# A change to a kernel

A Trainium2 kernel in raw Bass. Each change is traced through the code before it is run; then its result is given, and at the end why.

## The inputs

From the reference program:

~~~python
D_MODEL = 1024
BATCH = 1
SEQ = 2048
DEPTH = 1
DEC_BATCH = 8
DEC_SEQ = 8
PAST_LEN = 4096
PAGE_SIZE = 128
SSM_WIDTH = D_MODEL // 2
SSM_GROUP = 16
N_SSM_GROUPS = SSM_WIDTH // SSM_GROUP
SSM_STATE = 64
ATTN_WIDTH = D_MODEL - SSM_WIDTH
HEAD_DIM = 64
N_HEADS = ATTN_WIDTH // HEAD_DIM
N_KV_HEADS = 2
GQA = N_HEADS // N_KV_HEADS
KV_WIDTH = N_KV_HEADS * HEAD_DIM
IN_WIDTH = SSM_WIDTH + ATTN_WIDTH + 2 * KV_WIDTH
WINDOW = 128
BLOCK = 128
NUM_BUCKETS = 32
MAX_DISTANCE = 128
N_EXPERT_GROUPS = 4
EXPERTS_PER_GROUP = 4
N_EXPERTS = N_EXPERT_GROUPS * EXPERTS_PER_GROUP
TOP_K = 2
D_EXPERT = 256
N_MOD = 6
EPS = 1e-6
NEG_INF = -1e30
kernel_name = "hymba_s5_swa_sink_hmoe_decode_step"
~~~

The reference program's inputs, by name, type and shape:

~~~text
x_prompt: float32 [1, 2048, 1024]
x_sample: float32 [8, 8, 1024]
cache_k: float32 [1, 8, 128, 2, 64]
cache_v: float32 [1, 8, 128, 2, 64]
state_ssm_re: float32 [1, 8, 32, 64]
state_ssm_im: float32 [1, 8, 32, 64]
c_prompt: float32 [1, 1024]
c_sample: float32 [8, 1024]
rel_bias_table: float32 [32, 8]
w_ada: float32 [1, 1024, 6144]
b_ada: float32 [1, 6144]
g_pre_mix: float32 [1, 1024]
g_post_mix: float32 [1, 1024]
g_pre_ffn: float32 [1, 1024]
g_post_ffn: float32 [1, 1024]
w_in: float32 [1, 1024, 1280]
ssm_lam_re: float32 [1, 32, 64]
ssm_lam_im: float32 [1, 32, 64]
ssm_log_dt: float32 [1, 32]
ssm_b_re: float32 [1, 32, 64, 16]
ssm_b_im: float32 [1, 32, 64, 16]
ssm_c_re: float32 [1, 32, 16, 64]
ssm_c_im: float32 [1, 32, 16, 64]
ssm_d: float32 [1, 512]
w_glu: float32 [1, 512, 512]
b_glu: float32 [1, 512]
attn_sinks: float32 [1, 8]
g_ssm_out: float32 [1, 512]
g_attn_out: float32 [1, 512]
w_out: float32 [1, 1024, 1024]
w_group_router: float32 [1, 1024, 4]
b_group_router: float32 [1, 4]
w_expert_router: float32 [1, 1024, 4, 4]
b_expert_router: float32 [1, 4, 4]
w_exp_gate: float32 [1, 16, 1024, 256]
w_exp_up: float32 [1, 16, 1024, 256]
w_exp_down: float32 [1, 16, 256, 1024]
~~~

## The kernel

This version passes the check below. Parts that the changes do not touch are left out, as marked.

~~~python
import math
from contextlib import ExitStack
import numpy as np
import concourse.bass as bass
from concourse import mybir
F32 = mybir.dt.float32
F32R = mybir.dt.float32r
BF16 = mybir.dt.bfloat16
I32 = mybir.dt.int32
U32 = mybir.dt.uint32
ALU = mybir.AluOpType
ACT = mybir.ActivationFunctionType
AX = mybir.AxisListType
P = 128
D = 1024
KD = D // P
# ... lines 17 to 30 left out
WIN = 128
NBUCKET = 32
NH, NKV, GQ = 8, 2, 4
NE, EPG, NEG_ = 16, 4, 4
# ... lines 35 to 37 left out
class Semaphores:
# ... lines 39 to 42 left out
    def get(self, name):
        self.held.append(self.nc.alloc_semaphore(name=name))
# ... lines 45 to 58 left out
    def sb(self, name, shape, dt=F32):
        return self.stack.enter_context(self.nc.sbuf_tensor(f"{self.tag}_{name}", shape, dt))
# ... lines 61 to 66 left out
class Routing:
    def place(self, nc, area, at):
        self.area, self.at = area, at
# ... lines 70 to 75 left out
    def constants(self, s):
        self.first_gu = [s.sem(f"first_gu{e}") for e in range(NSL)]
        self.x2_stored, self.hn_stored = s.sem("x2_stored"), s.sem("hn_stored")
        self.rc, self.before = (s.stack.enter_context(s.nc.sbuf_tensor(f"route_{n}", [P, w], F32, side="right")) for n, w in (("rc", RCW), ("before", P)))
# ... lines 80 to 85 left out
class Steps:
    def __init__(self, eng, sem):
        self.eng, self.sem, self.base, self.n = eng, sem, 0, 0
    def then(self, ins):
        ins.then_inc(self.sem, 1)
        self.n += 1
        self.eng.wait_ge(self.sem, self.base + self.n)
    def mark(self, ins):
        ins.then_inc(self.sem, 1)
        self.n += 1
# ... lines 96 to 124 left out
def front(nc, T, top, cT):
    with Stage(nc, top, "fr") as s:
# ... lines 127 to 149 left out
        ident, junk = s.sb("ident", [P, P]), s.sb("junk", [P, D], BF16)
# ... lines 151 to 164 left out
        ps_t, ps_m, ps_x = s.ps("ps_t", [P, 2, 512]), s.ps("ps_m", [P, 3, 512]), s.ps("ps_x", [P, 3, 512])
# ... lines 166 to 176 left out
        squared, meaned, rooted, rstd_ready = (s.sem(n) for n in ("squared", "meaned", "rooted", "rstd"))
        hn_ready, t_done, moved_a, moved_v = s.sem("hn_ready"), s.sem("t_done"), s.sem("moved_a"), s.sem("moved_v")
        mm_done, out_a, out_v = s.sem("mm_done"), s.sem("out_a"), s.sem("out_v")
        reduced, sins, step, pstep, e_ready, singles = (s.sem(n) for n in ("reduced", "sins", "step", "pstep", "e_ready", "singles"))
# ... lines 181 to 276 left out
        def _(pool):
# ... lines 278 to 284 left out
            for h in range(2):
                at = 64 + 32 * h
# ... lines 287 to 536 left out
        def _(dve):
# ... lines 538 to 540 left out
            def ts(out, a, s1, s2, o1, o2):
                then(vec.tensor_scalar(out, a, s1, s2, o1, o2))
            def tt(out, a, b, op):
                then(vec.tensor_tensor(out, a, b, op))
# ... lines 545 to 568 left out
            def move(t):
                for h in range(2):
                    part = slice(4 * h, 4 * h + 4)
# ... lines 572 to 823 left out
        self.tab, self.neg, self.hot = s.sb("tab", [NBUCKET + 1, NH]), s.sb("neg", [NBUCKET + 1, COPIES, NH]), s.sb("hot", [NBUCKET + 1, BW])
# ... lines 825 to 849 left out
        sb = held.sb
        self.ident, self.sink, self.bias = sb("ident", [P, P]), sb("sink", [P, NH]), sb("bias", [P, NH, 2 * WIN])
# ... lines 852 to 872 left out
        sb = s.sb
        self.fin, self.fins, self.mod = sb("fin", [NG, P]), sb("fins", [P, 2, P]), sb("mod", [P, 2, 512])
# ... lines 875 to 892 left out
        for r, part in enumerate(("re", "im")):
# ... lines 894 to 901 left out
def s5(nc, T, top, cT, first, proj_stored):
    with Stage(nc, top, "s5") as s:
        ident, swap = first.ident, s.sb("swap", [P, P])
        res = first.results = ScanResults(s, first.scan_stored)
        u, us, y, ys, fin, fins, mod = res.u, res.us, res.y, res.ys, res.fin, res.fins, res.mod
# ... lines 907 to 921 left out
        states, y_done, yT_ready, y_flipped, y_out = (s.sem(n) for n in ("states", "y_done", "yT_ready", "y_flipped", "y_out"))
        turned, added, g_ready, a_ready, b_ready, h_ready = (s.sem(n) for n in ("turned", "added", "g_ready", "a_ready", "b_ready", "h_ready"))
# ... lines 924 to 996 left out
        def _(act):
            C = nc.scalar.activation
# ... lines 999 to 1191 left out
RG = 32
PIECES = 4
class MixingWeights:
    def __init__(self, held, plan):
        sb = held.sb
        self.w_rt, self.b_rt = sb("w_rt", [P, KD, RG]), sb("b_rt", [P, NR])
        self.b_glu, self.g_s, self.g_a = sb("b_glu", [P, SW]), sb("g_s", [P, SW]), sb("g_a", [P, AW])
        self.mod = sb("mod", [P, 2, 3, D])
        at = -(-held.nc.sbuf_base // 32) * 32
# ... lines 1201 to 1209 left out
        sb = held.sb
        self.y, self.at, self.z2 = sb("y", [P, 2, SW]), sb("at", [P, 2, AW]), sb("z2", [P, 2, SW])
# ... lines 1212 to 1258 left out
        sb = s.sb
# ... lines 1260 to 1263 left out
def attention(nc, T, top, mw, first, early, staging):
# ... lines 1265 to 1267 left out
    with Stage(nc, top, "at") as s:
        ident, bias, sink, qk = first.ident, first.bias, first.sink, first.qk
# ... lines 1270 to 1283 left out
        ps_s, ps_q, ps_t, ps_o = s.ps("ps_s", [P, 4, 512]), s.ps("ps_q", [P, 512]), s.ps("ps_t", [P, 2, 512]), s.ps("ps_o", [P, 512])
# ... lines 1285 to 1422 left out
        def _(dve):
# ... lines 1424 to 1431 left out
            def minima(p, half):
# ... lines 1433 to 1443 left out
                else:
                    k0 = WIN * blocks_of(ORDER[p])[0]
                    dve.wait_ge(sunk, 1)
                    for h in HEADS[half]:
                        at = h % 2 * 2 * WIN
# ... lines 1449 to 1518 left out
        def _(pe):
# ... lines 1520 to 1550 left out
            def scores(p, half):
# ... lines 1552 to 1562 left out
                else:
                    t = ORDER[p]
                    k0 = WIN * blocks_of(t)[0]
                    for g in range(2):
                        for kv in range(NKV):
                            rows, h = slice(kv * HD, (kv + 1) * HD), kv * GQ + 2 * half + g
                            at = g * 2 * WIN
# ... lines 1570 to 1572 left out
            def turn(p, half):
# ... lines 1574 to 1583 left out
                else:
                    for n, h in enumerate(HEADS[half]):
                        for k in blocks_of(ORDER[p]):
                            at = (n % 2 * 2 + k) * P
# ... lines 1588 to 1645 left out
def mixing(nc, T, top, m, lg, plan, ident):
    with Stage(nc, top, "mx") as s:
        w_rt, b_glu, g_s, g_a, mod = m.w_rt, m.b_glu, m.g_s, m.g_a, m.mod
        y, at, x = m.y, m.at, s.sb("x", [P, 2, D])
# ... lines 1650 to 1659 left out
        ps_t, ps_g, ps_m, ps_z = s.ps("ps_t", [P, 2, 512]), s.ps("ps_g", [P, 512]), s.ps("ps_m", [P, 2, D]), s.ps("ps_z", [P, 512])
# ... lines 1661 to 1663 left out
        S = {n: s.sem(n) for n in names}
        blk = s.block()
        HALF = NPT // 2
        LAST = NT - 1
# ... lines 1668 to 1673 left out
        def run(eng, step, pairs=HALF - 1):
# ... lines 1675 to 1749 left out
        def _(pool):
            nc.gpsimd.memset(half[:, :], -0.5).then_inc(S["halved"], 1)
            pool.wait_ge(S["halved"], 1)
            def power(u, src, col, n, scales, part, ready):
                pool.wait_ge(S[src], u.t + 1)
                pool.sem_inc(S["passed"], 1)
                a = st[:, u.par, :]
                for m, c in enumerate(scales):
                    last = nc.gpsimd.tensor_scalar(a[:, col + m:col + m + 1], a[:, col + m:col + m + 1], c, EPS, ALU.mult, ALU.add)
                    last.then_inc(S[part], 1)
                pool.wait_ge(S[part], u.t * len(scales) + len(scales))
# ... lines 1761 to 1775 left out
        def _(act):
# ... lines 1777 to 1783 left out
            def square_attn(u):
                A(j4[:, :], at[:, u.par, :], ACT.Square, accum_out=st[:, u.par, 5:6]).then_inc(S["ss5"], 1)
# ... lines 1786 to 1832 left out
            for n in ("sq_ready", "th1_ready"):
                act.sem_inc(S[n], 2)
# ... lines 1835 to 1842 left out
            end = Tile(0, LAST)
            act.dma_start(x2v[:, LAST:LAST + 1, :], x[:, end.par, :].unsqueeze(1)).then_inc(plan.x2_stored, 16)
            act.wait_ge(S["hn_ready"], NT)
            act.dma_start(hnv[:, LAST:LAST + 1, :], hn[:, end.par, :].unsqueeze(1)).then_inc(plan.hn_stored, 16)
# ... lines 1847 to 1850 left out
        def _(dve):
# ... lines 1852 to 1860 left out
            def move_z(u, hi=zT[:, :, :], lo=z_lo[:, :, :]):
                dve.wait_ge(S["z_hi"], u.t + 1)
                vec.tensor_tensor(lo, ps_z[:, :].rearrange("p (k n) -> p k n", k=4), hi.bitcast(F32), ALU.subtract).then_inc(S["z_moved"], 1)
            def move_h(u):
                for h in range(2):
                    part = slice(4 * h, 4 * h + 4)
                    dve.wait_ge(S["h_moved_a"], u.t * 2 + h + 1)
                    vec.tensor_tensor(h_lo[:, part, :], ps_t[:, h, :].rearrange("p (k n) -> p k n", k=4), hT[:, part, :].bitcast(F32),
                                      ALU.subtract).then_inc(S["h_moved_v"], 1)
# ... lines 1870 to 1876 left out
            def norms(u):
                dve.wait_ge(S["r34"], u.t + 1)
                vec.scalar_tensor_tensor(hc[:, u.par, 0:SW], o4[:, :], st[:, u.par, 6:7], g_s[:, :], ALU.mult, ALU.mult)
                vec.scalar_tensor_tensor(hc[:, u.par, SW:], at[:, u.par, :], st[:, u.par, 7:8], g_a[:, :], ALU.mult, ALU.mult).then_inc(S["hc_ready"], 1)
# ... lines 1881 to 1928 left out
            for n, k in (("z_ready", 1), ("glu_used", 1), ("mix_used", 2), ("lg_used", 1), ("g_step", 2), ("w_ready", 2)):
                dve.sem_inc(S[n], k)
# ... lines 1931 to 1952 left out
        def _(pe):
# ... lines 1954 to 1992 left out
            def route(u):
# ... lines 1994 to 1996 left out
                for k in range(KD):
                    at = k % 4 * RG
# ... lines 1999 to 2026 left out
            end = Tile(0, LAST)
# ... lines 2028 to 2037 left out
NWHOLE, NPAIR = 38, 5
# ... lines 2039 to 2041 left out
NSL = 3
# ... lines 2043 to 2054 left out
MAGIC_R = 12582912.0
RC = {}
# ... lines 2057 to 2072 left out
def moe(nc, T, top, lg, plan_in):
    E16 = [P, NT, NE]
    with Stage(nc, top, "ex") as s:
        rc, before = plan_in.rc, plan_in.before
# ... lines 2077 to 2079 left out
        wd_hi, ident = s.sb("wd_hi", [P, 2, D], F32R), s.sb("ident", [P, P])
        own = lambda name, at, shape, dt=F32: nc.alloc_sbuf_tensor_at(f"ex_{name}", shape, dt, offset=at)
        at = -(-nc.sbuf_base // 32) * 32
        x_lo_odd = s.sb("x_lo_odd", [P, KD, P], F32R)
        before_h, ones_h, A = own("before_h", at, [P, P], BF16), own("ones_h", at + 256, [P, P], BF16), own("A", at + 512, E16, BF16)
        f17 = {n: own(n, at + 1088 + k * 96, [P, NT]) for k, n in enumerate(("mg", "gp", "m1", "m2", "e2", "den", "top1"))}
        f68 = {n: own(n, at + 1760 + k * 288, [P, NT, 4]) for k, n in enumerate(("ohg", "eq", "ex", "sel", "tmp", "oh1", "oh2"))}
        plan_in.fence(s)
        s.sb("gap", [P, 16])
        nt, end, begin = s.sb("nt", [P, NE]), s.sb("end", [P, NE]), s.sb("begin", [P, NE])
        sd, st_, sp_ = (s.sb(n, [P, 2 * NT]) for n in ("sd", "stau", "srow"))
        tail = s.sb("tail", [P, NT, 4])
# ... lines 2092 to 2098 stand in the diff
        wgu, wd = plan_in.wgu, plan_in.wd
        x, at_xT = s.sb("x", [P, U, D + 4]), -(-nc.sbuf_base // 32) * 32
        xT = [s.sb(f"xT{n}", [P, KD, P], F32R) for n in range(2)]
        xT_whole = [own(f"xT_whole{n}", at_xT + n * KD * P * 4, [P, KD, P]) for n in range(2)]
        at_x_lo = -(-nc.sbuf_base // 32) * 32
# ... lines 2104 to 2108 left out
        wd_lo, a_hi, a_lo = (s.sb(n, [P, 2, k], F32R) for n, k in (("wd_lo", D), ("a_hi", P), ("a_lo", P)))
        wd_spare = [own("wd_spare0", at_wd_hi, [P, 2, D]), own("wd_spare1", at_row5, [P, 2, D])]
        aT = own("aT", at_row5 + 2 * D * 4, [P, 2, P])
        at_lo = -(-nc.sbuf_base // 32) * 32
        w_lo = s.sb("w_lo", [P, 2, KD * 2 * DE], F32R)
# ... lines 2114 to 2120 stand in the diff
        cmp_h = o_all[0:1, 0:2 * NHALF * NE].rearrange("p (a h e) -> p a h e", a=2, e=NE)
        hits = [o_all[:, a:a + (NT * NTILE + 1) // 2].bitcast(BF16)[:, 0:NT * NTILE].rearrange("p (t n) -> p t n", n=NTILE) for a in (6 * TE, 2 * TE)]
        sumt, slot = o_all[:, 4 * TE:5 * TE].rearrange("p (e t) -> p e t", t=NT), o_all[:, 5 * TE:6 * TE].rearrange("p (t e) -> p t e", e=NE)
        ps_t, ps_h, ps_a, ps_o = s.ps("ps_t", [P, 2, 512]), s.ps("ps_h", [P, 2, 512]), s.ps("ps_a", [P, 512]), s.ps("ps_o", [P, D])
        G2 = wd[:, 4 * D:6 * D].rearrange("p (n d) -> p n d", d=D)
        spare_hi, spare_lo = (nc.alloc_sbuf_tensor_at(f"ex_spare{n}", [P, 8, D], F32, offset=at) for n, at in enumerate((at_hi, at_lo)))
        x2_first, row5 = own("x2_first", at_x_lo, [P, D]), own("row5", at_row5, [P, 768])
        x2_of = lambda t: x2_first[:, :] if t < 1 else spare_hi[:, t - 1, :] if t < 5 else spare_lo[:, t - 5, :] if t < 9 else wgu[:, (t - 9) * D:(t - 8) * D]
        w5 = lambda k: wd[:, k * D:(k + 1) * D] if k < 6 else w5_rest[:, k - 6, :]
        bias5, gain5, c5 = row5[:, 0:256], row5[:, 256:512], row5[:, 512:768].rearrange("p (k n) -> p k n", k=KD)
        norm, eps = s.sb("norm", [P, NT, 3]), s.sb("eps", [P, 1])
# ... lines 2132 to 2138 stand in the diff
        C = {n: rc[:, a:a + w] for n, (a, w) in RC.items()}
        half = lambda n: slice(0, NT) if n == 0 else slice(NT, 2 * NT)
        blk = s.block()
        for n in range(U):
# ... lines 2143 to 2149 left out
        for e in range(NSL):
# ... lines 2151 to 2156 left out
        LAST = NT - 1
# ... lines 2158 to 2172 left out
        def _(sp):
            w_row5 = T["w_ada"][0, :, 5 * D:6 * D].rearrange("(k p) n -> p k n", p=P)
            sp.sem_inc(S["gu", 0], 32)
            sp.sem_inc(S["d", 0], 16)
            sp.dma_start(ident[:, :], T["ident"]).then_inc(S["ident_in"], 16)
            sp.dma_start(wd[:, :].rearrange("p (k n) -> p k n", n=D), w_row5[:, 0:6, :]).then_inc(S["w5_in"], 16)
            sp.dma_start(c5, T["cT"].rearrange("p (k n) -> p k n", k=KD)).then_inc(S["w5_in"], 16)
            plan_in.load_first(sp, T, range(NSL - 1, NSL))
            sp.wait_ge(plan_in.hn_stored, 16)
            sp.dma_start(w5_rest[:, :, :], w_row5[:, 6:8, :]).then_inc(S["w5_in"], 16)
            sp.wait_ge(S["mm5"], 1)
            for e in range(NSL):
                sp.dma_start(d_slots[:, e, :, :], dv[:, e, :, :]).then_inc(S["first_d", e], 16)
            def store_row5():
                sp.wait_ge(S["row5"], 1)
                for a in range(4):
                    sp.dma_start(T["mods"][:, 5, a * 256:(a + 1) * 256], bias5[32 * a:32 * a + NRW, :]).then_inc(S["out5"], 16)
            sp.wait_ge(S["planned"], 1)
            def expert(t):
                e = sp.value_load(plan[0:1, 0, bass.ds(t, 1)], min_val=0, max_val=NE - 1)
                fresh = sp.value_load(plan[0:1, 1, bass.ds(t, 1)], min_val=0, max_val=1)
                return e, fresh, sp.value_load(plan[0:1, 2, bass.ds(t, 1)], min_val=0, max_val=NSL - 1)
            def gate_up_weights(t, n):
                e, fresh, slot = expert(t)
                sp.wait_ge(S["w_split"], t * PARTS + PARTS)
                for half, view in enumerate((gv, uv)):
                    sp.dma_start(gu_slots[:, bass.ds(slot, 1), half, :], view[:, bass.ds(e, 1), :], cond=fresh).then_inc(S["gu", n], 16)
            def down_weights(t, n):
                e, fresh, slot = expert(t)
                sp.wait_ge(S["d_done"], t + 1)
                sp.dma_start(d_slots[:, bass.ds(slot, 1), :, :], dv[:, bass.ds(e, 1), :, :], cond=fresh).then_inc(S["d", n], 16)
# ... lines 2204 to 2224 left out
            def half_gate_up(step, side):
                ring = GU_RING[side]
                e, there = half_expert(step, side, side == 0 and 1 <= step < ring)
                if step >= ring:
                    sp.wait_ge(S["gu_done"], NWHOLE + step - ring + 1)
                elif side or step == 0:
                    sp.wait_ge(S["w_split"], (NWHOLE + NSL) * PARTS)
                else:
                    sp.wait_ge(S["gu_done"], NWHOLE - 1 if step < 3 else NWHOLE)
                for half, view in enumerate((gv, uv)):
                    sp.dma_start(gu_of(step, side)[:, half, :].unsqueeze(1), view[:, bass.ds(e, 1), :], **there).then_inc(S["half_gu", side, step % ring], 16)
            def half_down(step, side):
                ring = D_RING[side]
                e, there = half_expert(step, side, side == 0 and 1 <= step < ring)
                if step >= ring:
                    sp.wait_ge(S["d_done"], NSL + NWHOLE + step - ring + 1)
                elif side or step == 0:
                    sp.wait_ge(S["d_split"], 2 * NWHOLE)
                else:
                    sp.wait_ge(S["d_done"], NSL + NWHOLE)
                sp.dma_start(d_of(step, side).unsqueeze(1), dv[:, bass.ds(e, 1), :, :], **there).then_inc(S["half_d", side, step % ring], 16)
            def load_x2_past(step, tiles):
                sp.wait_ge(S["gu_done"], NWHOLE + step + 1)
# ... lines 2248 to 2253 left out
            sp.wait_ge(S["halved"], 1)
# ... lines 2255 to 2285 left out
            sp.wait_ge(S["d_done"], NSL + NTILE)
            sp.wait_ge(S["out5"], 4 * 16)
            sp.dma_start(G2[:, 0, :], mod_row(T, 5)).then_inc(S["G2_in"], 16)
            sp.wait_ge(S["st_even"], (EVEN + 1) * 16)
            sp.wait_ge(S["st_odd"], (ODD + 1) * 16)
            for t in range(NT):
                load_f(t)
                if t == 8:
                    for b in range(DB):
                        sp.dma_start(G2[b * DT:(b + 1) * DT, 1, :], mod_row(T, 5, 1 + b, DT)).then_inc(S["G2_samples"], 16)
            sp.wait_ge(S["y_out"], NT * 16)
        @blk.gpsimd
        def _(pool):
            pool.dma_start(free[0:16, 0:2], T["rconst"][0:16, 0:2]).then_inc(S["st_even"], 16)
            pool.dma_start(free[0:16, 2:4], T["rconst"][0:16, 2:4]).then_inc(S["st_odd"], 16)
            nc.gpsimd.memset(row5[:, 0:512], 0.0).then_inc(S["cleared5"], 1)
            pool.wait_ge(S["cleared5"], 1)
            for a in range(4):
# ... lines 2304 to 2309 stand in the diff
            chain = Steps(pool, S["weighed"])
            def weigh(t):
                n = t % U
                pool.wait_ge(S["x", n], (t // U + 1) * 16)
                chain.then(nc.gpsimd.tensor_scalar(eq2[:, :], x[:, n, D + 2:], C["place"][:, t:t + 1], None, ALU.is_equal))
                chain.then(nc.gpsimd.tensor_tensor(wt2[:, :], eq2[:, :], x[:, n, D:D + 2], ALU.mult))
                nc.gpsimd.tensor_tensor(wt[:, n:n + 1], wt2[:, 0:1], wt2[:, 1:2], ALU.add).then_inc(S["wt_ready"], 1)
            def gather(t):
                pool.indirect_dma_start(x[:, t % U, :], None, T["hn2"], bass.IndirectOffsetOnAxis(rows[:, t:t + 1], 0)).then_inc(S["x", t % U], 16)
            def store(t):
# ... lines 2320 to 2322 left out
                pool.indirect_dma_start(T["acc"], bass.IndirectOffsetOnAxis(to[:, t:t + 1], 0), o[:, t % 2, :], None, compute_op=ALU.add).then_inc(sem("st", t % 2), 16)
            def refill(t):
                pool.wait_ge(S["x_flipped"], t + 1)
# ... lines 2326 to 2331 left out
            pool.wait_ge(S["to_ready"], 1)
# ... lines 2333 to 2340 left out
            for n, t in enumerate(BY_POOL):
                pool.wait_ge(S["x2", t], 16)
                pool.wait_ge(S["gained"], n + 1)
                nc.gpsimd.tensor_tensor(f_of(t), f_of(t), x2_of(t), ALU.add).then_inc(S["y_pool"], 1)
        @blk.scalar
        def _(act):
            act.sem_inc(S["o_out_a"], 2)
            A = nc.scalar.activation
            act.wait_ge(S["de"], 1)
            A(f68["ex"][:, :, :], f68["ex"][:, :, :], ACT.Exp).then_inc(S["exped"], 1)
            act.wait_ge(S["de"], 2)
            A(f17["e2"][:, :], f17["e2"][:, :], ACT.Exp).then_inc(S["exped"], 1)
            def move_x(t, par):
                act.wait_ge(S["x_flipped"], t + 1)
                for h in range(2):
                    A(xT[par][:, 4 * h:4 * h + 4, :], ps_t[:, h, :].rearrange("p (k n) -> p k n", k=4), ACT.Copy).then_inc(S["x_moved_a"], 1)
            def round_w(t, par, parts, slot):
                for c in parts:
                    A(w_hi[:, par, c * PW:(c + 1) * PW], wgu[:, bass.ds(slot * (KD * 2 * DE) + c * PW, PW)], ACT.Copy).then_inc(S["w_rounded"], 1)
# ... lines 2360 to 2362 left out
            def gate(t, par):
                act.wait_ge(S["gu_done"], t + 1)
                A(th[:, :], ps_h[:, par, 0:DE], ACT.Tanh, scale=0.5).then_inc(S["th_ready"], 1)
# ... lines 2366 to 2368 left out
            def round_d(t, n, q, slot):
                act.wait_ge(S["d", n], q * 16 + 16)
                for k in range(2):
                    A(wd_hi[:, k, :], wd[:, bass.ds(slot * (2 * D) + k * D, D)], ACT.Copy).then_inc(S["d_rounded"], 1)
            def slot_of(t):
                return act.value_load(plan[0:1, 2, bass.ds(t, 1)], min_val=0, max_val=NSL - 1)
            def out(t, par, q):
                act.wait_ge(S["d_done"], t + NSL + 1)
# ... lines 2377 to 2381 left out
            act.wait_ge(S["tailed"], 1)
            act.dma_start(T["hn2"].rearrange("(n p) d -> p n d", p=P)[:, :, D:], tail[:, :, :]).then_inc(S["tail_out"], 16)
            act.wait_ge(plan_in.x2_stored, 16)
            for n in range(2):
                act.wait_ge(S["hit"], n + 1)
                if n == 0:
                    for t in range(NT):
                        last = A(Tq[:, t, 1, :], hits[0][:, t, :], ACT.Copy, scale=float(t))
                    last.then_inc(S["tiled"], 1)
                A(Tq[:, half(n), 0, :], hits[n], ACT.Copy, scale=C["q"]).then_inc(S["numbered"], 1)
            move_x(0, 0)
            act.wait_ge(S["planned"], 1)
# ... lines 2394 to 2423 left out
            def move_x_whole(t):
                act.wait_ge(S["x_flipped"], t + 1)
                for h in range(2):
                    A(xT_whole[t % 2][:, 4 * h:4 * h + 4, :], ps_t[:, h, :].rearrange("p (k n) -> p k n", k=4), ACT.Copy).then_inc(S["x_moved_a"], 1)
# ... lines 2428 to 2439 left out
            act.wait_ge(S["eps_set"], 1)
            A(norm[:, 0, 1:2], eps[:, :], ACT.Sqrt).then_inc(S["warm"], 1)
            act.wait_ge(S["warm"], 1)
            act.wait_ge(S["x_moved_a"], 2 * NTILE)
            act.wait_ge(S["G2_in"], 16)
            A(ps_gain, G2[:, 0, :], ACT.Copy).then_inc(S["gain_moved"], 1)
            def root(t):
                R = rows_of(t)
                act.wait_ge(S["f", t], 16)
                A(junk[R, :], f_of(t)[R, :], ACT.Square, accum_out=norm[R, t, 0:1]).then_inc(S["summed"], 1)
                act.wait_ge(S["summed"], t + 1)
                A(norm[R, t, 1:2], norm[R, t, 0:1], ACT.Sqrt, scale=1.0 / D, bias=eps[R, :]).then_inc(S["rooted"], 1)
            def store_y(t):
                if t in BY_POOL:
                    act.wait_ge(S["y_pool"], BY_POOL.index(t) + 1)
                else:
                    act.wait_ge(S["y_ready"], BY_DVE.index(t) + 1)
                dst = T["o_y_sample"].rearrange("b t d -> (b t) d") if t == LAST else yv[:, t, :]
                act.dma_start(dst, f_of(t)[rows_of(t), :]).then_inc(S["y_out"], 16)
# ... lines 2459 to 2465 left out
        def _(dve):
            vec = nc.vector
            dve.sem_inc(S["w_split"], NSL * PARTS)
            chain = Steps(dve, S["step"])
            tt = lambda o, a, b, op: chain.then(vec.tensor_tensor(o, a, b, op))
            ts = lambda o, a, x, y, p, q: chain.then(vec.tensor_scalar(o, a, x, y, p, q))
            red = lambda o, a, op: chain.then(vec.tensor_reduce(o, a, AX.X, op))
# ... lines 2473 to 2482 left out
            vec.memset(eps[:, :], EPS).then_inc(S["eps_set"], 1)
# ... lines 2484 to 2487 left out
            vec.tensor_tensor(ex[:, :, :], gl, over4(mg), ALU.subtract).then_inc(S["de"], 1)
            dve.wait_ge(S["de"], 1)
# ... lines 2490 to 2495 left out
            vec.tensor_tensor(e2, m2, m1, ALU.subtract).then_inc(S["de"], 1)
            dve.wait_ge(S["de"], 2)
# ... lines 2498 to 2502 left out
            vec.tensor_tensor(A[:, :, :], OH[:, 0, :, :], OH[:, 1, :, :], ALU.add).then_inc(S["hot"], 1)
            dve.wait_ge(S["exped"], 2)
# ... lines 2505 to 2510 left out
            dve.wait_ge(S["counted"], 1)
            counts = prod[:, 1, :, :].rearrange("p t e -> p (t e)").rearrange("p (e t) -> p e t", e=NE)
            chain.then(vec.tensor_copy(counts, ps_c.rearrange("p (t e) -> p e t", t=NT)))
            chain.then(vec.tensor_tensor_scan(sumt[:, :, :].rearrange("p e t -> p (e t)"), C["keep"], counts.rearrange("p e t -> p (e t)"), 0.0, ALU.mult, ALU.add))
            ts(nt[:, :], sumt[:, :, NT - 1], 1.0 / P, (HROWS - 1.0) / P - 0.5 + 0.5 / P, ALU.mult, ALU.add)
            ts(nt[:, :], nt[:, :], MAGIC_R, None, ALU.add, ALU.bypass)
            chain.then(vec.scalar_tensor_tensor(nt[:, :], nt[:, :], -MAGIC_R, C["least"], ALU.add, ALU.max))
            chain.mark(vec.scalar_tensor_tensor(odd[:, :], nt[:, :], -float(P), sumt[:, :, NT - 1], ALU.mult, ALU.add))
            chain.then(vec.tensor_tensor_scan(end[:, :], ones16[:, :], nt[:, :], 0.0, ALU.mult, ALU.add))
            ts(odd[:, :], odd[:, :], 0.5, None, ALU.is_ge, ALU.bypass)
            chain.then(vec.tensor_tensor_scan(odd_end[:, :], ones16[:, :], odd[:, :], 0.0, ALU.mult, ALU.add))
            ts(begin[:, 0:1], end[:, NE - 1:NE], odd_end[:, NE - 1:NE], -float(NWHOLE), ALU.add, ALU.add)
            ts(begin[:, :], odd_end[:, :], begin[:, 0:1], None, ALU.is_gt, ALU.bypass)
            tt(begin[:, :], begin[:, :], odd[:, :], ALU.mult)
# ... lines 2525 to 2530 stand in the diff
            chain.then(vec.tensor_scalar(top_row[:, :], end[:, NE - 1:NE].broadcast_to([P, NE]), float(P), float(SPLIT_AT), ALU.mult, ALU.max))
            chain.then(vec.tensor_tensor_scan(odd_end[:, :], ones16[:, :], odd[:, :], 0.0, ALU.mult, ALU.add))
            chain.mark(vec.tensor_tensor(top_row[:, :], top_row[:, :], end_row[:, :], ALU.subtract))
            tt(odd_at[:, :], odd_end[:, :], odd[:, :], ALU.subtract)
            chain.mark(vec.scalar_tensor_tensor(odd_at[:, :], odd_at[:, :], float(HROWS), top_row[:, :], ALU.mult, ALU.add))
            tt(sumt[:, :, :], sumt[:, :, :], counts, ALU.subtract)
            tt(sumt[:, :, :], sumt[:, :, :], begin[:, :].unsqueeze(2).broadcast_to([P, NE, NT]), ALU.add)
            tt(slot[:, :, :], sumt[:, :, :].rearrange("p e t -> p t e"), ps_r.rearrange("p (t e) -> p t e", t=NT), ALU.add)
            beyond, by_tile = prod[:, 0, :, :], lambda a: a[:, :].unsqueeze(1).broadcast_to([P, NT, NE])
            tt(beyond, slot[:, :, :], by_tile(end_row), ALU.is_ge)
# ... lines 2541 to 2551 left out
            dve.sem_inc(S["tailed"], 1)
# ... lines 2553 to 2555 left out
            ts(st_[:, :], st_[:, :], -MAGIC_R, None, ALU.add, ALU.bypass)
            chain.then(vec.scalar_tensor_tensor(sp_[:, :], st_[:, :], -float(P), sd[:, :], ALU.mult, ALU.add))
            wide_t, wide_p = [P, NT, NTILE], [P, NT, P]
            for n in range(2):
                vec.tensor_tensor(hits[n], st_[:, half(n)].unsqueeze(2).broadcast_to(wide_t), C["tau"].unsqueeze(1).broadcast_to(wide_t), ALU.is_equal).then_inc(S["hit"], 1)
            dve.wait_ge(plan_in.x2_stored, 16)
            dve.wait_ge(S["hit"], 2)
            vec.tensor_tensor(Tq[:, half(1), 1, :], hits[1], C["tile"][:, half(1)].unsqueeze(2).broadcast_to(wide_t), ALU.mult).then_inc(S["tiled_late"], 1)
            for n in range(2):
                vec.tensor_tensor(Pm[:, half(n), :], sp_[:, half(n)].unsqueeze(2).broadcast_to(wide_p), C["iota"].unsqueeze(1).broadcast_to(wide_p), ALU.is_equal).then_inc(S["matched"], 1)
            def split_w(t, par, parts, slot):
                for c in parts:
# ... lines 2568 to 2601 stand in the diff
                    dve.wait_ge(S["x_moved_a"], t * 2 + h + 1)
                    vec.tensor_tensor(x_lo[par][:, part, :], ps_t[:, h, :].rearrange("p (k n) -> p k n", k=4), xT[par][:, part, :].bitcast(F32),
                                      ALU.subtract).then_inc(S["x_moved_v"], 1)
            def split_d(t, slot):
                dve.wait_ge(S["a_moved"], t + 1)
                vec.scalar_tensor_tensor(a_lo[:, :, :], ps_a[:, 0:2 * P].rearrange("p (k n) -> p k n", k=2), 0.5, a_hi[:, :, :].bitcast(F32), ALU.mult, ALU.subtract).then_inc(S["a_split"], 1)
                for k in range(2):
                    dve.wait_ge(S["d_rounded"], t * 2 + k + 1)
                    vec.tensor_tensor(wd_lo[:, k, :], wd[:, bass.ds(slot * (2 * D) + k * D, D)], wd_hi[:, k, :].bitcast(F32), ALU.subtract).then_inc(S["d_split"], 1)
            def slot_of(t):
                return dve.value_load(plan[0:1, 2, bass.ds(t, 1)], min_val=0, max_val=NSL - 1)
            split_w(0, 0, range(1, PARTS), 0)
            def plan_halves():
                wide_h = [1, NHALF, NE]
                expert_h, there, rest = (eh[:, n, :] for n in range(3))
                past = top_row[0:1, 0:1]
# ... lines 2618 to 2627 left out
                ts(expert_h, expert_h, NE - 1.0, None, ALU.min, ALU.bypass)
                ts(there, rest, -1.0, 2.0 * NE, ALU.mult, ALU.add)
                ts(there, there, 1.0, None, ALU.min, ALU.bypass)
                vec.tensor_copy(plan_h[:, :, :], eh[:, 0:2, :]).then_inc(S["halved"], 1)
                dve.wait_ge(S["halved"], 1)
            def gate(t, n):
                par = n % 2
                dve.wait_ge(S["th_ready"], t + 1)
                vec.scalar_tensor_tensor(sg[:, :], th[:, :], 1.0, ps_h[:, par, 0:DE], ALU.add, ALU.mult).then_inc(S["sg_ready"], 1)
                dve.wait_ge(S["sg_ready"], t + 1)
# ... lines 2638 to 2643 stand in the diff
            split_w(1, 1, range(PARTS // 2, PARTS), slot_of(1))
            dve.wait_ge(S["consts5"], 8 * 16)
            vec.tensor_tensor(bias5, ps_h[:, 1, 0:256], bias5, ALU.add).then_inc(S["mod5"], 1)
            dve.wait_ge(S["mod5"], 1)
            vec.tensor_tensor(bias5, bias5, gain5, ALU.mult).then_inc(S["row5"], 1)
# ... lines 2649 to 2652 left out
            dve.wait_ge(S["out5"], 4 * 16)
# ... lines 2654 to 2672 left out
            def finish(t):
                R = rows_of(t)
                dve.wait_ge(S["rooted"], t + 1)
                vec.reciprocal(norm[R, t, 2:3], norm[R, t, 1:2]).then_inc(S["rstd"], 1)
                dve.wait_ge(S["rstd"], t + 1)
                gain = G2[R, 1, :] if t == LAST else ps_gain
                if t in BY_POOL:
                    vec.scalar_tensor_tensor(f_of(t), f_of(t), norm[R, t, 2:3], gain, ALU.mult, ALU.mult).then_inc(S["gained"], 1)
                    return
                vec.scalar_tensor_tensor(ps_f[R, :], f_of(t)[R, :], norm[R, t, 2:3], gain, ALU.mult, ALU.mult).then_inc(S["g_ready"], 1)
                dve.wait_ge(S["g_ready"], BY_DVE.index(t) + 1)
                if t >= NKEPT:
                    dve.wait_ge(S["x2", t], 16)
                vec.tensor_tensor(f_of(t)[R, :], ps_f[R, :], x2_of(t)[R, :], ALU.add).then_inc(S["y_ready"], 1)
            dve.wait_ge(S["gain_moved"], 1)
            for t in range(NT):
                if t == LAST:
                    dve.wait_ge(S["G2_samples"], DB * 16)
                finish(t)
        @blk.tensor
        def _(pe):
            pe.sem_inc(S["d_done"], NSL)
            pe.wait_ge(S["hot"], 1)
# ... lines 2696 to 2701 stand in the diff
                pe.wait_ge(S["numbered"], n + 1)
                for i in range(half(n).start, half(n).stop):
                    last = nc.tensor.matmul(ps_i, Pm[:, i, :], Tq[:, i, :, :].rearrange("p a n -> p (a n)"), start=(i == 0), stop=(i == 2 * NT - 1))
            last.then_inc(S["turned"], 1)
            pe.wait_ge(S["w5_in"], 3 * 16)
# ... lines 2707 to 2709 left out
            last.then_inc(S["mm5"], 1)
            x_columns = lambda n, k: x[:, n, 0:D].rearrange("p (c k) -> p k c", k=KD)[:, k, :]
            def flip_x(t, n, q, first=False):
                pe.wait_ge(S["x", n], q * 16 + 16)
                if not first:
                    pe.wait_ge(S["x_moved_v"], t * 2)
# ... lines 2716 to 2728 stand in the diff
                    last = nc.tensor.transpose(ps_a[:, k * P:(k + 1) * P], a[:, k * P:(k + 1) * P], ident[:, :])
                last.then_inc(S["a_flipped"], 1)
            def down(t):
                pe.wait_ge(S["a_moved"], t + 1)
                pe.wait_ge(S["a_split"], t + 1)
                pe.wait_ge(S["d_split"], t * 2 + 2)
                for c in range(2):
                    at = slice(c * 512, (c + 1) * 512)
                    pe.wait_ge(S["o_out_a"], t * 2 + c + 1)
                    for k in range(2):
                        last = three_products(nc, ps_o[:, at], a_hi[:, k, :], a_lo[:, k, :], wd_hi[:, k, at], wd_lo[:, k, at], k == 0, k == 1)
                last.then_inc(S["d_done"], 1)
            def steps(t0, i, n):
                for k in range(1, n + 1):
                    gate_up(t0 + k, k % U)
# ... lines 2744 to 2753 stand in the diff
            with pe.Fori(0, NWHOLE // U - 1) as i:
                steps(i * U, i, U)
            def flip_x_whole(t):
                pe.wait_ge(S["x", t % U], (t // U + 1) * 16)
                pe.wait_ge(*((S["x_moved_v"], t * 2) if t == NWHOLE else (S["x_moved_a"], t * 2)))
                for k in range(KD):
                    last = nc.tensor.transpose(ps_t[:, k // 4, k % 4 * P:(k % 4 + 1) * P], x_columns(t % U, k), ident[:, :])
                last.then_inc(S["x_flipped"], 1)
            def gate_up_halves(t):
                pe.wait_ge(S["x_moved_a"], t * 2 + 2)
                step = t - NWHOLE
# ... lines 2765 to 2770 left out
                last.then_inc(S["gu_done"], 1)
            def down_halves(t):
# ... lines 2773 to 2776 left out
                for c in range(2):
                    at = slice(c * 512, (c + 1) * 512)
# ... lines 2779 to 2811 left out
def hybrid_layer(nc, T):
# ... lines 2813 to 2815 left out
    with Semaphores(nc) as top, Stage(nc, None, "kept") as kept, Stage(nc, top, "route") as route:
        lg = kept.sb("lg", [P, NT, NR])
        with Semaphores(nc) as late, Stage(nc, late, "held") as held:
# ... lines 2819 to 2823 left out
            with Stage(nc, late, "mw") as weights:
                plan = Routing()
# ... lines 2826 to 2857 left out
~~~

## The check

Each version is built for the chip and then run in the instruction-level simulator with its race detector on. The run must end, and the outputs must be finite and agree with the reference within bounds. A version can fail by a data race, a semaphore race, a deadlock, NaN or inf, wrong values, a read of memory that it has not written, or a refusal by the build. The simulator fills memory that was never written with NaN and refuses most reads of bytes that still belong to an earlier tile.

## Change 1, to the kernel above

~~~diff
--- before.py
+++ after.py
@@ -2092,7 +2092,8 @@
         wts, sf = (tail[:, :, 2 * n:2 * n + 2].rearrange("p t k -> p k t") for n in range(2))
         rowf, none, rows, to = s.sb("rowf", [P, NTILE]), s.sb("none", [P, NTILE]), s.sb("rows", [P, NTILE], U32), s.sb("to", [P, NTILE], U32)
         eq2, wt2, wt = s.sb("eq2", [P, 2]), s.sb("wt2", [P, 2]), s.sb("wt", [P, U])
-        et, plan = s.sb("et", [1, 4, NWHOLE]), s.sb("plan", [1, 3, NWHOLE], I32)
+        plan = s.sb("plan", [1, 3, NWHOLE], I32)
+        listed, both = s.sb("listed", [P, 3, NE]), s.sb("both", [P, 2, NE])
         eh, plan_h = s.sb("eh", [1, 3, NHALF]), s.sb("plan_h", [1, 2, NHALF], I32)
         used, odd, odd_end, odd_at, end_row, top_row = (s.sb(n, [P, NE]) for n in ("used", "odd", "odd_end", "odd_at", "end_row", "top_row"))
         ones16 = s.sb("ones16", [P, NE])
@@ -2114,7 +2115,6 @@
         w5_rest = nc.alloc_sbuf_tensor_at("ex_w5_rest", [P, 2, D], F32, offset=at_lo + KD * 2 * DE * 4)
         gates = s.sb("gates", [P, 3 * DE])
         th, sg, a = (gates[:, n * DE:(n + 1) * DE] for n in range(3))
-        cmp = gates[0:1, 0:NWHOLE * NE].rearrange("p (t e) -> p t e", e=NE)
         o, free = plan_in.o, s.sb("free", [16, 4])
         o_all, TE = o[:, :, :].rearrange("p n d -> p (n d)"), NT * NE
         OH, prod = (o_all[:, n * 2 * TE:(n + 1) * 2 * TE].rearrange("p (k t e) -> p k t e", k=2, e=NE) for n in range(2))
@@ -2132,7 +2132,7 @@
         f_of = lambda t: spare_hi[:, t + 4, :] if t < 4 else spare_lo[:, t, :] if t < 8 else wgu[:, t * D:(t + 1) * D] if t < 12 else x[:, t - 12, 0:D] if t < 16 else wd[:, 2 * D:3 * D]
         ps_gain, ps_f = (a[:, :, :].rearrange("p n d -> p (n d)") for a in (ps_t, ps_h))
         junk = wd[:, 3 * D:4 * D]
-        names = ("halved G2_in G2_samples eps_set warm tailed hit tiled tiled_late numbered tail_out weighed wt_ready to_ready summed rooted rstd gained gain_moved y_pool g_ready y_ready y_out cleared5 consts5 w5_in mm5 mod5 row5 out5 ident_in step de exped hot counted planned matched turned rows_ready x_flipped x_moved_a x_moved_v w_rounded w_split d_rounded d_split a_split gu_done th_ready "
+        names = ("halved ended listing listed spread_out G2_in G2_samples eps_set warm tailed hit tiled tiled_late numbered tail_out weighed wt_ready to_ready summed rooted rstd gained gain_moved y_pool g_ready y_ready y_out cleared5 consts5 w5_in mm5 mod5 row5 out5 ident_in step de exped hot counted planned matched turned rows_ready x_flipped x_moved_a x_moved_v w_rounded w_split d_rounded d_split a_split gu_done th_ready "
                  "sg_ready a_ready a_flipped a_moved d_done o_out_a st_even st_odd").split()
         S = {n: s.sem(n) for n in names}
         ps_r, ps_c, ps_i = ps_o[:, 0:NT * NE], ps_o[:, 512:512 + NT * NE], ps_a[:, 0:2 * NTILE]
@@ -2304,6 +2304,36 @@
                 q = slice(a * 256, (a + 1) * 256)
                 pool.dma_start(bias5[32 * a:32 * a + NRW, :], T["b_ada"][:, 5 * D + a * 256:5 * D + (a + 1) * 256].partition_broadcast(NRW)).then_inc(S["consts5"], 16)
                 pool.dma_start(gain5[32 * a:32 * a + NRW, :], T["g_post_ffn"][:, q].partition_broadcast(NRW)).then_inc(S["consts5"], 16)
+            def list_tiles():
+                steps = Steps(pool, S["listing"])
+                tt = lambda o, a, b, op: nc.gpsimd.tensor_tensor(o, a, b, op)
+                ts = lambda o, a, x, y, p, q: nc.gpsimd.tensor_scalar(o, a, x, y, p, q)
+                past, order, before_it = (listed[:, n, :] for n in range(3))
+                steps.mark(ts(both[:, 0, :], end[:, :], end[:, NE - 1:NE], None, ALU.is_lt, ALU.bypass))
+                steps.mark(ts(both[:, 1, :], nt[:, :], 0.5, None, ALU.is_ge, ALU.bypass))
+                steps.mark(ts(past, end[:, :], C["q"], None, ALU.is_lt, ALU.bypass))
+                steps.then(ts(before_it, end[:, :], 1.0, C["q"], ALU.add, ALU.is_lt))
+                steps.then(tt(both[:, 0, :], both[:, 0, :], both[:, 1, :], ALU.mult))
+                steps.mark(tt(order, past, both[:, 0, :], ALU.mult))
+                steps.then(tt(before_it, before_it, both[:, 0, :], ALU.mult))
+                for n in (8, 4, 2, 1):
+                    steps.then(tt(listed[:, :, 0:n], listed[:, :, 0:n], listed[:, :, n:2 * n], ALU.add))
+                expert, at, last_at, fresh, far, third = past[:, 0:1], order[:, 0:1], before_it[:, 0:1], order[:, 1:2], past[:, 2:3], before_it[:, 1:2]
+                steps.mark(ts(expert, expert, NE - 1.0, None, ALU.min, ALU.bypass))
+                steps.mark(ts(third, at, 1.0 / NSL, 0.5 / NSL - 0.5, ALU.mult, ALU.add))
+                steps.mark(ts(far, at, 1.0 - NSL, None, ALU.add, ALU.bypass))
+                steps.then(ts(fresh, at, last_at, None, ALU.not_equal, ALU.bypass))
+                steps.mark(ts(third, third, MAGIC_R, None, ALU.add, ALU.bypass))
+                steps.then(tt(past[:, 3:4], expert, at, ALU.subtract))
+                steps.mark(ts(third, third, -MAGIC_R, None, ALU.add, ALU.bypass))
+                steps.then(tt(far, far, past[:, 3:4], ALU.max))
+                steps.mark(ts(third, third, -float(NSL), None, ALU.mult, ALU.bypass))
+                steps.then(ts(far, far, 0.5, None, ALU.is_ge, ALU.bypass))
+                steps.mark(tt(fresh, fresh, far, ALU.mult))
+                steps.then(tt(third, third, at, ALU.add))
+            pool.wait_ge(S["ended"], 1)
+            list_tiles()
+            pool.sem_inc(S["listed"], 1)
             pool.wait_ge(plan_in.hn_stored, 16)
             pool.wait_ge(S["tail_out"], 16)
             pool.wait_ge(S["rows_ready"], 1)
@@ -2525,6 +2555,7 @@
             chain.mark(vec.tensor_tensor(odd[:, :], odd[:, :], begin[:, :], ALU.subtract))
             tt(nt[:, :], nt[:, :], begin[:, :], ALU.add)
             chain.then(vec.tensor_tensor_scan(end[:, :], ones16[:, :], nt[:, :], 0.0, ALU.mult, ALU.add))
+            dve.sem_inc(S["ended"], 1)
             tt(begin[:, :], end[:, :], nt[:, :], ALU.subtract)
             ts(begin[:, :], begin[:, :], float(P), None, ALU.mult, ALU.bypass)
             chain.mark(vec.tensor_scalar(end_row[:, :], end[:, :], float(P), None, ALU.mult))
@@ -2568,34 +2599,19 @@
                     dve.wait_ge(S["w_rounded"], t * PARTS + c + 1)
                     vec.tensor_tensor(w_lo[:, par, c * PW:(c + 1) * PW], wgu[:, bass.ds(slot * (KD * 2 * DE) + c * PW, PW)],
                                       w_hi[:, par, c * PW:(c + 1) * PW].bitcast(F32), ALU.subtract).then_inc(S["w_split"], 1)
+            dve.wait_ge(S["spread_out"], 1)
+            vec.tensor_copy(plan[:, :, :], ps_t[0:1, 0, 0:3 * NWHOLE].rearrange("p (a t) -> p a t", a=3)).then_inc(S["planned"], 1)
             split_w(0, 0, range(1), 0)
+            dve.wait_ge(S["planned"], 1)
             dve.wait_ge(S["turned"], 1)
             chain.then(vec.tensor_copy(rowf[:, :], ps_i[:, NTILE:]))
             chain.then(vec.scalar_tensor_tensor(rowf[:, :], rowf[:, :], float(P), ps_i[:, 0:NTILE], ALU.mult, ALU.add))
             vec.tensor_scalar(rows[:, :], rowf[:, :], -1.0, 0.0, ALU.add, ALU.max).then_inc(S["rows_ready"], 1)
             by_expert = lambda a: a[0:1, :].unsqueeze(1)
-            tt(cmp[:, :, :], C["tau"][0:1, 0:NWHOLE].unsqueeze(2).broadcast_to([1, NWHOLE, NE]), by_expert(end).broadcast_to([1, NWHOLE, NE]), ALU.is_ge)
-            ts(none[:, :], rowf[:, :], 0.0, None, ALU.is_equal, ALU.bypass)
-            chain.then(vec.scalar_tensor_tensor(none[:, :], none[:, :], C["nowhere"], rowf[:, :], ALU.mult, ALU.add))
-            vec.tensor_scalar(to[:, :], none[:, :], -1.0, None, ALU.add).then_inc(S["to_ready"], 1)
-            expert, fresh, slot_w, order = (et[:, n, :] for n in range(4))
-            red(expert, cmp[:, :, :], ALU.add)
-            ts(expert, expert, NE - 1.0, None, ALU.min, ALU.bypass)
-            tt(used[0:1, :], end[0:1, :], end[0:1, NE - 1:NE].broadcast_to([1, NE]), ALU.is_lt)
-            chain.then(vec.scalar_tensor_tensor(used[0:1, :], nt[0:1, :], 0.5, used[0:1, :], ALU.is_ge, ALU.mult))
-            tt(cmp[:, :, :], cmp[:, :, :], by_expert(used).broadcast_to([1, NWHOLE, NE]), ALU.mult)
-            red(order, cmp[:, :, :], ALU.add)
-            chain.mark(vec.memset(fresh[:, 0:1], 0.0))
-            tt(slot_w, expert, order, ALU.subtract)
-            tt(fresh[:, 1:], order[:, 1:], order[:, 0:NWHOLE - 1], ALU.not_equal)
-            chain.then(vec.scalar_tensor_tensor(slot_w, order, 1.0 - NSL, slot_w, ALU.add, ALU.max))
-            chain.then(vec.scalar_tensor_tensor(fresh, slot_w, 0.5, fresh, ALU.is_gt, ALU.mult))
-            ts(slot_w, order, 1.0 / NSL, 0.5 / NSL - 0.5, ALU.mult, ALU.add)
-            ts(slot_w, slot_w, MAGIC_R, None, ALU.add, ALU.bypass)
-            ts(slot_w, slot_w, -MAGIC_R, None, ALU.add, ALU.bypass)
-            chain.then(vec.scalar_tensor_tensor(slot_w, slot_w, -float(NSL), order, ALU.mult, ALU.add))
-            vec.tensor_copy(plan[:, :, :], et[:, 0:3, :]).then_inc(S["planned"], 1)
-            dve.wait_ge(S["planned"], 1)
+            def targets():
+                ts(none[:, :], rowf[:, :], 0.0, None, ALU.is_equal, ALU.bypass)
+                chain.then(vec.scalar_tensor_tensor(none[:, :], none[:, :], C["nowhere"], rowf[:, :], ALU.mult, ALU.add))
+                vec.tensor_scalar(to[:, :], none[:, :], -1.0, None, ALU.add).then_inc(S["to_ready"], 1)
             def move_x(t, par):
                 for h in range(2):
                     part = slice(4 * h, 4 * h + 4)
@@ -2638,6 +2654,7 @@
                 dve.wait_ge(S["wt_ready"], t + 1)
                 vec.scalar_tensor_tensor(a[:, :], sg[:, :], wt[:, n:n + 1], ps_h[:, par, DE:], ALU.mult, ALU.mult).then_inc(S["a_ready"], 1)
             move_x(0, 0)
+            targets()
             dve.wait_ge(S["mm5"], 1)
             split_w(1, 1, range(PARTS // 2), slot_of(1))
             move_x(1, 1)
@@ -2696,6 +2713,11 @@
             a16 = A[:, :, :].rearrange("p t e -> p (t e)")
             nc.tensor.matmul(ps_r, before_h[:, :], a16, start=True, stop=True)
             nc.tensor.matmul(ps_c, ones_h[:, :], a16, start=True, stop=True).then_inc(S["counted"], 1)
+            pe.wait_ge(S["ident_in"], 16)
+            pe.wait_ge(S["listed"], 1)
+            for n, column in enumerate((listed[:, 0, 0:1], listed[:, 1, 1:2], listed[:, 2, 1:2])):
+                last = nc.tensor.matmul(ps_t[0:1, 0, n * NWHOLE:(n + 1) * NWHOLE], column, ident[:, 0:NWHOLE], start=True, stop=True)
+            last.then_inc(S["spread_out"], 1)
             for n in range(2):
                 pe.wait_ge(S["matched"], n + 1)
                 pe.wait_ge(S["tiled_late" if n else "tiled"], 1)
@@ -2716,13 +2738,14 @@
                 for k in range(KD):
                     last = nc.tensor.transpose(ps_t[:, k // 4, k % 4 * P:(k % 4 + 1) * P], x_columns(n, k), ident[:, :])
                 last.then_inc(S["x_flipped"], 1)
-            def gate_up(t, n):
+            def gate_up(t, n, part=range(KD)):
                 pe.wait_ge(S["x_moved_v"], t * 2 + 2)
                 pe.wait_ge(S["w_split"], (t + NSL + 1) * PARTS)
                 halves = [w[:, n % 2, :].rearrange("p (h m) -> p h m", h=2) for w in (w_hi, w_lo)]
-                for k in range(KD):
+                for k in part:
                     last = three_products(nc, ps_h[:, n % 2, :], xT[n % 2][:, k, :], x_lo[n % 2][:, k, :], by_k(halves[0], k), by_k(halves[1], k), k == 0, k == KD - 1)
-                last.then_inc(S["gu_done"], 1)
+                if part.stop == KD:
+                    last.then_inc(S["gu_done"], 1)
             def flip_a(t):
                 pe.wait_ge(S["a_ready"], t + 1)
                 for k in range(2):
@@ -2744,10 +2767,11 @@
                     flip_x(t0 + k + 2, (k + 2) % U, i + (k + 2) // U)
                     down(t0 + k - 1)
                     flip_a(t0 + k)
-            pe.wait_ge(S["ident_in"], 16)
+            pe.wait_ge(S["planned"], 1)
             flip_x(0, 0, 0, True)
+            gate_up(0, 0, range(KD // 2))
             flip_x(1, 1, 0)
-            gate_up(0, 0)
+            gate_up(0, 0, range(KD // 2, KD))
             flip_x(2, 2, 0)
             flip_a(0)
             pe.wait_ge(S["mod5"], 1)
~~~

### Trace

1. Hunks in order.
 - Buffers: `et` [1,4,38] goes; `listed` [P,3,16] and `both` [P,2,16] come, and `plan` moves up.
 - `cmp` over `gates` goes.
 - Four semaphores come: `ended`, `listing`, `listed`, `spread_out`.
 - Pool gets `list_tiles()` ahead of its `hn_stored` wait.
 - DVE gets `sem_inc(S["ended"],1)` after the final scan of `end`.
 - DVE's plan arithmetic is replaced by a copy out of `ps_t`; the `to` computation becomes `targets()`, called after `move_x(0, 0)`.
 - PE gets three matmuls into `ps_t` bank 0, a `planned` wait before the first flip, and `gate_up(0,0)` split around `flip_x(1,1,0)`.

2. Meaning of C["q"]. Rows are built as tile*128 + q part, then `-1.0`, with rowf 0 meaning none, so q = p+1. The old test was tau >= end. New `past` is end < p+1, which is end <= p: the same count with p as the tile. `before_it` is end+1 < p+1, which is end <= p-1: the previous tile.

3. Trips. At p=0, `past` hits only experts with end 0; their nt is 0, so `both[:,1]` clears them and order is 0. `before_it` needs end < 0, giving 0. `not_equal` gives fresh 0, which is what the removed memset gave. At p=5 with ends 2,5,5,9,...: past counts 3 and order counts the two with nt>0 (end 2 and the first 5). At p-1=4 the count is 1, so fresh = 1 before the far factor. far = max(2-2, 3-2) = 1, so fresh stays 1. Slot: 2/3 - 1/3 = 0.33 rounds to 0, times -3, plus 2 = 2. At p=37 with every tile used up, expert may be 16 and is cut to 15, and the last end is dropped by `end < end[NE-1]`. These match the old formulas; old `is_gt 0.5` and new `is_ge 0.5` agree on integers.

4. Could a Pool step read a stale value? The Trainium skill says consecutive Pool instructions are no barrier between cores, but each core keeps its own 16 partitions, and all operands here share partitions. `then` waits for the total of marks and thens. Counts: three marks and a then give 4; the product of `both` gives 5; a mark and a then give 7; the halving loop n=8,4,2,1 gives 11. The next group (expert, third, far, fresh) ends at 15. `third` +MAGIC is followed by a then at 17 before `third` -MAGIC; that is followed by 19 before the multiply; 21 precedes `third + at`, which ends at 23. `past[:,3:4]` is written at 17 and read at 19. Every dependent pair has a `then` between.

5. Scratch columns: do they clobber sums? After the loop, columns 0 hold the sums. Writes go to `order[:,1:2]`, `past[:,2:3]`, `past[:,3:4]` and `before_it[:,1:2]`, all dead partials. Expert is altered in place in column 0 of `past` only. No clash.

6. Inputs of the Pool code. `end` is complete by `chain.then(...scan(end...))`, and the increment follows that wait. `nt` was finished by the `tt` before it. Printed later lines only read both (`begin = end - nt`, `end_row`). C["q"] lies in `rc`; DVE reads `C["keep"]` and `C["least"]` from it before `ended`, so Pool inherits whatever wait covered its load; that wait is not printed. All 128 partitions of `end` are filled, since `ones_h` gives counts in each.

7. Spread matmuls. lhsT is [128,1], rhs `ident[:,0:38]`, output partition 0, 38 columns: out[t] = listed[t]. All partitions are finite, so no 0*NaN. Small integers times an identity stay exact. Three `start=True` in one bank clear bits but not data, and each group is closed and disjoint in columns, so the first two keep their values. Column order is 0:38 expert, 38:76 fresh, 76:114 slot, and the copy's `(a t)` view matches the readers of plan rows 0, 1, 2. `ident_in` is waited before these reads. fp32 PSUM read to int32 SBUF is legal on DVE.

8. ps_t bank 0 ownership. DVE reads after `spread_out`, carried by the last matmul, and matmuls complete in order. The next writer is `flip_x(0,0,0,True)`, which skips its own wait but now follows `pe.wait_ge(S["planned"], 1)`, the increment on the copy itself. ACT's `move_x` needs `x_flipped`. The mm5 result sits in `ps_h[:,1]` and `ps_i` in `ps_a`. No conflict.

9. Cycle check. DVE waits `spread_out` after issuing `matched`; PE needs `counted`'s predecessors, `ident_in` and `listed`; Pool needs `ended`, which DVE issued long before. Pool's earlier waits are only `cleared5`. SP issues ident before any long wait. The chain is acyclic. Slot 0 weights: DVE already needed w_rounded part 0 before `planned`, and now needs less.

10. `to_ready` now comes after DVE's `move_x(0,0)`, which needs `x_flipped` 1, which needs Pool's gather 0. If Pool waited `to_ready` before that gather, all would stop. `rows_ready` is a separate semaphore waited earlier, and lines 2326 to 2331, before the `to_ready` wait, are left out; whether the first gathers are there is not shown. `gather` uses only `rows`, and the separate signal points to them being there.

11. Split gate_up. First call: `x_moved_v >= 2` and `w_split >= 4*PARTS`. DVE does parts 1.. of tile 0, then `move_x(0,0)`, neither needing flip 1. Then `mm5` (earlier on PE), half of split_w(1), and `move_x(1,1)`, needing `x_flipped` 2 from PE after the first half. k=0..3 starts the group, k=4..7 ends it in `ps_h` bank 0; the transposes between go to ps_t banks, so bits are untouched. `range(4).stop` is 4, so `gu_done` rises once. `flip_x(1)` waits `x_moved_v >= 2`. Writes during the group go to xT[1] and x_lo[1], parity 1.

12. What `planned` guarded when it came late. SP has already passed `mm5`, hence `turned`. ACT waits it after `move_x(0,0)`. Weight loads have their own w_split and d_done waits. DVE keeps a wait on it before `slot_of`.

13. Dropped write: `used[0:1,:]` is no longer written, though still declared. Does `plan_halves` read it? Its lines 2618 to 2627 are left out; the printed ones use top_row and eh. `cmp` and `et` have no printed reader left.

14. Placement. SBUF goes from 608 to 192+128 bytes, so later buffers move down 288 bytes, a multiple of 32. `listed` is written before `hn_stored`; could it lie on a mixing tile still being stored? It stands between `end`/`tail` and `odd`, all written equally early, within under 3 KB, while one half of mixing's `x` is 4096 bytes; such a live tile would have hit those too. Where the shift moves later buffers against the old hn tile is not printed.

15. Weighing. Arithmetic, orders, PSUM use and the cycle check all close on printed lines. What remains is unseen: the place of the first gathers, a hidden read of `used`, and the 288-byte shift. The riskiest new access is the matmul into ps_t before the first flip, closed by `pe.wait_ge(S["planned"], 1)`. The forecast is a pass.

Verdict before the run: it passes the check (chance of passing: 80 in 100).

### Result

The version was refused by the build.

~~~text
AssertionError: tensor_scalar on nc.gpsimd: op0=not_equal and op1=bypass must each be one of bypass, add, subtract, mult, max, min, is_equal, is_gt, is_ge, is_le, is_lt, the Pool engine's TENSOR_SCALAR op set (neuron-cc: NCC_IXCG966 "Instruction engine check failed (Pool)"; a bit-vector op pair is a Vector-engine-only form there, NCC_IBIR766). not_equal and the bit-vector ops run on nc.vector.tensor_scalar; divide, pow, mod and abs_max on neither engine's tensor_scalar
  line 2297, in moe: @blk.gpsimd
  line 2335, in _: list_tiles()
  line 2325, in list_tiles: steps.then(ts(fresh, at, last_at, None, ALU.not_equal, ALU.bypass))
  line 2310, in <lambda>: ts = lambda o, a, x, y, p, q: nc.gpsimd.tensor_scalar(o, a, x, y, p, q)
~~~

## Trying a fix

The build refuses `not_equal` as op0 of a Pool `tensor_scalar`. The op comes from the change's line `steps.then(ts(fresh, at, last_at, None, ALU.not_equal, ALU.bypass))`, where `ts` is `nc.gpsimd.tensor_scalar`. The removed plan code used `ALU.not_equal` through `vec`, which the message allows. A repair on Pool needs the same 0 or 1 from an op in the Pool set. `at` sums `end < q` times the mask `both[:, 0, :]`; `last_at` sums `end + 1 < q` times the same mask. Every expert counted in the second is counted in the first, so `at >= last_at`, and inequality means exactly `at > last_at`. `is_gt` is in the listed set and keeps the work on Pool. The other printed Pool `tensor_scalar` calls of the change use only listed ops.

~~~diff
--- before.py
+++ after.py
@@ -2323,5 +2323,5 @@
                 steps.mark(ts(third, at, 1.0 / NSL, 0.5 / NSL - 0.5, ALU.mult, ALU.add))
                 steps.mark(ts(far, at, 1.0 - NSL, None, ALU.add, ALU.bypass))
-                steps.then(ts(fresh, at, last_at, None, ALU.not_equal, ALU.bypass))
+                steps.then(ts(fresh, at, last_at, None, ALU.is_gt, ALU.bypass))
                 steps.mark(ts(third, third, MAGIC_R, None, ALU.add, ALU.bypass))
                 steps.then(tt(past[:, 3:4], expert, at, ALU.subtract))
~~~

`is_gt` stands in the message's own list and gives the same flag, since the previous tile's count never exceeds the current one. No buffer, wait or step count changes, so the totals of `listing` stay at 23. The build stopped at this line, so later refusals may be hidden, such as `ALU.max` in a Pool `tensor_tensor`. The 288-byte shift and the left-out place of the first gathers also remain unseen. A pass is more likely than not. Chance of passing: 77 in 100.

The patched version was refused by the build.

~~~text
AssertionError: tensor_tensor on nc.gpsimd: max with in0 dt.float32, in1 dt.float32 and out dt.float32 has no Pool-engine datapath: with a floating-point out the Pool engine runs only pow, or add, subtract and mult on floating-point inputs (neuron-cc: NCC_IBIR766 "the Pool engine only supports pow/add/subtract/mult for float TensorTensor", or NCC_IXCG966 / NCC_IXCG083 when in0 is a 32- or 64-bit integer); use nc.vector.tensor_tensor
  line 2297, in moe: @blk.gpsimd
  line 2335, in _: list_tiles()
  line 2329, in list_tiles: steps.then(tt(far, far, past[:, 3:4], ALU.max))
  line 2309, in <lambda>: tt = lambda o, a, b, op: nc.gpsimd.tensor_tensor(o, a, b, op)
~~~

### A second try, on top of the first

The first fault is gone: the build now passes the `fresh` comparison and stops four lines later at a second one that it hid. The message refuses `max` in a Pool `tensor_tensor` with float32 inputs and output, where only pow, add, subtract and mult run. The change's line is `steps.then(tt(far, far, past[:, 3:4], ALU.max))`. Both operands are one column wide, so the second can serve as the per-partition scalar of a `tensor_scalar`, whose Pool set in the first message includes `max`. `past[:, 3:4]` is complete by the `then` that reaches 17, ahead of this step at 19, so its value is there when read. The other printed `tt` calls in `list_tiles` use add, subtract and mult only, and its `ts` calls use listed ops.

~~~diff
--- before.py
+++ after.py
@@ -2327,5 +2327,5 @@
                 steps.then(tt(past[:, 3:4], expert, at, ALU.subtract))
                 steps.mark(ts(third, third, -MAGIC_R, None, ALU.add, ALU.bypass))
-                steps.then(tt(far, far, past[:, 3:4], ALU.max))
+                steps.then(ts(far, far, past[:, 3:4], None, ALU.max, ALU.bypass))
                 steps.mark(ts(third, third, -float(NSL), None, ALU.mult, ALU.bypass))
                 steps.then(ts(far, far, 0.5, None, ALU.is_ge, ALU.bypass))
~~~

The step computes the same maximum with a listed op and the same pointer-scalar form as the `fresh` comparison, which now builds. It still adds one to `listing`, so the waits stay right. Every op of `list_tiles` is then inside the sets of the two messages. What stays open is the race check and deadlock over left-out lines: the first gathers before the `to_ready` wait, and the buffers moved by 288 bytes. A pass is likely. Chance of passing: 80 in 100.

The patched version passed the check.

The run confirms that the build accepts both replacements and that the patched version, not run on a chip, passes the check. It tested them together, so neither was passed alone. The patch cures the fault for the check: same values, same step counts, no part of the change given up. The first cause says the removed `not_equal` went "through `vec`, which the message allows"; that line was a `vec.tensor_tensor`, while the message names `nc.vector.tensor_scalar`.

## Why change 1 failed

Two rules decide the case, and both come from the messages. Pool's `tensor_scalar` takes a fixed list of operations without `not_equal`. Pool's `tensor_tensor` with a floating-point output takes fewer, and `max` is not among them, although the scalar form has it.

Before the change neither operation ran on Pool. `not_equal` stood in a `vec.tensor_tensor`, and the maximum was the second operation of `vec.scalar_tensor_tensor(slot_w, order, 1.0 - NSL, slot_w, ALU.add, ALU.max)`. The move to Pool split that instruction into an add and a two-tensor `max`, which exposed the second fault behind the first.

On a chip. The build refuses this version, so no program exists and nothing reaches a chip.

The trace in hindsight. The forecast was wrong. Step 3 worked out the value of the first refused line ("`not_equal` gives fresh 0") and of the second ("far = max(2-2, 3-2) = 1"), and took for granted that Pool accepts both operations. Step 4 treated the Pool instructions only for ordering, and step 7 tested legality only for the PSUM read. No step set the operations of `list_tiles()` against the engine that now runs them.

The printed code showed where to look. The Pool `tensor_scalar` calls printed before the change use only `ALU.is_equal`, `ALU.mult` and `ALU.add`, and the printed Pool `tensor_tensor` calls only `ALU.mult` and `ALU.add`. The allowed sets themselves are known from the messages.

The recount of the steps holds, in the patched version too: 4, 5, 7, 11, 15, 17, 19, 21 and 23. So do the example at p=5 and the 288 bytes. The closing forecast of a pass is the step that falls with the omission. The doubts that step 15 left open did not fail the patched version in the check.

To carry over. When arithmetic moves from the Vector engine to Pool, check each ALU operation against the set that the Pool form of that very instruction accepts: `tensor_scalar` and `tensor_tensor` differ. Here `not_equal` is outside the first and float `max` outside the second. `is_gt` replaces `not_equal` only because the counts never decrease, and `max` fits the scalar form because its operand is one column wide.
